# Reordering of the SSD unit steps on ScalarE and VectorE between panels 36 and 52: mask, segments, exponent, decay product

A Trainium2 kernel in raw Bass, reviewed for correctness before it was run.

## The reference

~~~python
import math
import jax, jax.numpy as jnp
from jax import lax
import numpy as np
D_MODEL = 1024
BATCH = 1
SEQ = 512
DEPTH = 2
CHUNK = 64
N_MIXERS = 2
N_SSD_LAYERS = (DEPTH + 1) // 2
N_SWA_LAYERS = DEPTH // 2
EPS = 1e-6
D_FF = 4 * D_MODEL
SSD_HEAD_DIM = 64
SSD_INNER = (3 * D_MODEL) // 2
SSD_HEADS = SSD_INNER // SSD_HEAD_DIM
SSD_GROUPS = 4
SSD_STATE = 128
SSD_CONV = 4
SSD_GN = SSD_GROUPS * SSD_STATE
SSD_CONV_DIM = SSD_INNER + 2 * SSD_GN
SSD_IN = SSD_INNER + SSD_CONV_DIM + SSD_HEADS
SWA_HEAD_DIM = 64
SWA_Q_HEADS = D_MODEL // SWA_HEAD_DIM
SWA_KV_HEADS = 4
SWA_WINDOW = 128
SWA_WINDOW_CHUNKS = SWA_WINDOW // CHUNK
SWA_Q_WIDTH = SWA_Q_HEADS * SWA_HEAD_DIM
SWA_KV_WIDTH = SWA_KV_HEADS * SWA_HEAD_DIM
SWA_IN = SWA_Q_WIDTH + 2 * SWA_KV_WIDTH
MEM_TOKENS = 256
MEM_HEADS = 4
MEM_HEAD_DIM = 128
MEM_WIDTH = MEM_HEADS * MEM_HEAD_DIM
REL_BUCKETS = 32
REL_MAX_DIST = 128
kernel_name = "hybrid_ssd_swa_sink_memxattn_trunk"
def rmsnorm(x, g):
    xf = x.astype(jnp.float32)
    y = xf * lax.rsqrt(jnp.mean(xf * xf, axis=-1, keepdims=True) + EPS)
    return (y * g.astype(jnp.float32)).astype(x.dtype)
def causal_depthwise_conv(x, w, b):
    k = w.shape[0]
    c = x.shape[-1]
    y = lax.conv_general_dilated(x, w[:, None, :].astype(x.dtype), window_strides=(1,),
                                 padding=[(k - 1, 0)],
                                 dimension_numbers=("NWC", "WIO", "NWC"),
                                 feature_group_count=c)
    return y + b.astype(x.dtype)
def ssd_chunked_scan(xh, dt, A, Bm, Cm):
    b, s = xh.shape[:2]
    nc = s // CHUNK
    r = SSD_HEADS // SSD_GROUPS
    f32 = jnp.float32
    X = (xh.astype(f32) * dt[..., None]).reshape(b, nc, CHUNK, SSD_GROUPS, r, SSD_HEAD_DIM)
    dA = (dt * A).reshape(b, nc, CHUNK, SSD_GROUPS, r)
    Bc = Bm.astype(f32).reshape(b, nc, CHUNK, SSD_GROUPS, SSD_STATE)
    Cc = Cm.astype(f32).reshape(b, nc, CHUNK, SSD_GROUPS, SSD_STATE)
    cs = jnp.cumsum(dA, axis=2)
    causal = jnp.tril(jnp.ones((CHUNK, CHUNK), dtype=bool))[None, None, :, :, None, None]
    seg = cs[:, :, :, None] - cs[:, :, None, :]
    Lmat = jnp.exp(jnp.where(causal, seg, -jnp.inf))
    CB = jnp.einsum("bclgn,bcsgn->bclsg", Cc, Bc)
    y_diag = jnp.einsum("bclsgr,bcsgrp->bclgrp", CB[..., None] * Lmat, X)
    decay_states = jnp.exp(cs[:, :, -1:] - cs)
    states = jnp.einsum("bclgn,bclgrp->bcgrpn", Bc, X * decay_states[..., None])
    chunk_decay = jnp.exp(cs[:, :, -1])
    def step(h, inp):
        dec, st = inp
        return dec[..., None, None] * h + st, h
    h0 = jnp.zeros((b, SSD_GROUPS, r, SSD_HEAD_DIM, SSD_STATE), f32)
    _, prev = lax.scan(step, h0, (jnp.moveaxis(chunk_decay, 1, 0), jnp.moveaxis(states, 1, 0)))
    prev = jnp.moveaxis(prev, 0, 1)
    y_off = jnp.einsum("bclgn,bcgrpn->bclgrp", Cc, prev) * jnp.exp(cs)[..., None]
    return (y_diag + y_off).reshape(b, s, SSD_HEADS, SSD_HEAD_DIM)
def ssd_mixer(zxbcdt, conv_w, conv_b, dt_bias, A_log, D_skip, gate_norm):
    b, s = zxbcdt.shape[:2]
    z = zxbcdt[..., :SSD_INNER]
    xBC = zxbcdt[..., SSD_INNER:SSD_INNER + SSD_CONV_DIM]
    dt_raw = zxbcdt[..., SSD_INNER + SSD_CONV_DIM:]
    xBC = jax.nn.silu(causal_depthwise_conv(xBC, conv_w, conv_b))
    xh = xBC[..., :SSD_INNER].reshape(b, s, SSD_HEADS, SSD_HEAD_DIM)
    Bm = xBC[..., SSD_INNER:SSD_INNER + SSD_GN].reshape(b, s, SSD_GROUPS, SSD_STATE)
    Cm = xBC[..., SSD_INNER + SSD_GN:].reshape(b, s, SSD_GROUPS, SSD_STATE)
    dt = jax.nn.softplus((dt_raw + dt_bias).astype(jnp.float32))
    A = -jnp.exp(A_log.astype(jnp.float32))
    y = ssd_chunked_scan(xh, dt, A, Bm, Cm)
    y = y + D_skip.astype(jnp.float32)[:, None] * xh.astype(jnp.float32)
    y = y.reshape(b, s, SSD_INNER) * jax.nn.silu(z.astype(jnp.float32))
    yg = y.reshape(b, s, SSD_GROUPS, SSD_INNER // SSD_GROUPS)
    yg = yg * lax.rsqrt(jnp.mean(yg * yg, axis=-1, keepdims=True) + EPS)
    y = yg.reshape(b, s, SSD_INNER) * gate_norm.astype(jnp.float32)
    return y.astype(zxbcdt.dtype)
def t5_bucket(rel):
    nb = REL_BUCKETS // 2
    max_exact = nb // 2
    base = jnp.where(rel > 0, nb, 0)
    n = jnp.abs(rel)
    large = max_exact + (jnp.log(jnp.maximum(n, 1).astype(jnp.float32) / max_exact)
                         / math.log(REL_MAX_DIST / max_exact) * (nb - max_exact)).astype(jnp.int32)
    large = jnp.minimum(large, nb - 1)
    return base + jnp.where(n < max_exact, n, large)
def swa_sink_attention(q, k, v, sinks, rel_bias):
    b, s = q.shape[:2]
    nc = s // CHUNK
    g = SWA_Q_HEADS // SWA_KV_HEADS
    band = SWA_WINDOW_CHUNKS * CHUNK
    pad = band - CHUNK
    qb = q.reshape(b, nc, CHUNK, SWA_KV_HEADS, g, SWA_HEAD_DIM)
    kp = jnp.pad(k, ((0, 0), (pad, 0), (0, 0), (0, 0)))
    vp = jnp.pad(v, ((0, 0), (pad, 0), (0, 0), (0, 0)))
    kb = jnp.concatenate([kp[:, w * CHUNK:w * CHUNK + s].reshape(b, nc, CHUNK, SWA_KV_HEADS, SWA_HEAD_DIM)
                          for w in range(SWA_WINDOW_CHUNKS)], axis=2)
    vb = jnp.concatenate([vp[:, w * CHUNK:w * CHUNK + s].reshape(b, nc, CHUNK, SWA_KV_HEADS, SWA_HEAD_DIM)
                          for w in range(SWA_WINDOW_CHUNKS)], axis=2)
    scores = jnp.einsum("bcqkgd,bcjkd->bkgcqj", qb, kb,
                        preferred_element_type=jnp.float32) * (SWA_HEAD_DIM ** -0.5)
    qi = jnp.arange(CHUNK)[:, None]
    kj = jnp.arange(band)[None, :]
    bucket = t5_bucket((kj - pad) - qi)
    bias = jnp.transpose(rel_bias.astype(jnp.float32)[bucket], (2, 0, 1))
    scores = scores + bias.reshape(SWA_KV_HEADS, g, CHUNK, band)[None, :, :, None]
    key_pos = jnp.arange(nc)[:, None] * CHUNK - pad + jnp.arange(band)[None, :]
    valid = (key_pos >= 0)[None, None, None, :, None, :]
    scores = jnp.where(valid, scores, -jnp.inf)
    sink = sinks.astype(jnp.float32).reshape(1, SWA_KV_HEADS, g, 1, 1, 1)
    m = jnp.maximum(jnp.max(scores, axis=-1, keepdims=True), sink)
    p = jnp.exp(scores - m)
    denom = jnp.sum(p, axis=-1, keepdims=True) + jnp.exp(sink - m)
    p = (p / denom).astype(v.dtype)
    out = jnp.einsum("bkgcqj,bcjkd->bcqkgd", p, vb)
    return out.reshape(b, s, SWA_Q_WIDTH)
def memory_cross_attention(q_flat, mem_kv):
    b, s = q_flat.shape[:2]
    q = q_flat.reshape(b, s, MEM_HEADS, MEM_HEAD_DIM)
    mk = mem_kv[..., :MEM_WIDTH].reshape(b, -1, MEM_HEADS, MEM_HEAD_DIM)
    mv = mem_kv[..., MEM_WIDTH:].reshape(b, -1, MEM_HEADS, MEM_HEAD_DIM)
    sc = jnp.einsum("bshd,bmhd->bhsm", q, mk, preferred_element_type=jnp.float32) * (MEM_HEAD_DIM ** -0.5)
    p = jax.nn.softmax(sc, axis=-1).astype(mv.dtype)
    return jnp.einsum("bhsm,bmhd->bshd", p, mv).reshape(b, s, MEM_WIDTH)
def squared_relu_mlp(u, w_up, w_down):
    return jnp.square(jax.nn.relu(u @ w_up)) @ w_down
def setup_inputs(seed: int = 0) -> dict:
    key = jax.random.key(seed)
    ks = jax.random.split(key, 32)
    f32 = jnp.float32
    def nrm(k, shape, scale):
        return jax.random.normal(k, shape, f32) * scale
    def gain(k, shape):
        return 1.0 + 0.02 * jax.random.normal(k, shape, f32)
    dt0 = jnp.exp(jax.random.uniform(ks[5], (N_SSD_LAYERS, SSD_HEADS), f32,
                                     math.log(1e-3), math.log(1e-1)))
    return {
        "x": nrm(ks[0], (BATCH, SEQ, D_MODEL), 1.0),
        "mem": nrm(ks[1], (BATCH, MEM_TOKENS, D_MODEL), 1.0),
        "ssd_w_in": nrm(ks[2], (N_SSD_LAYERS, D_MODEL, SSD_IN + MEM_WIDTH), D_MODEL ** -0.5),
        "ssd_conv_w": nrm(ks[3], (N_SSD_LAYERS, SSD_CONV, SSD_CONV_DIM), SSD_CONV ** -0.5),
        "ssd_conv_b": nrm(ks[4], (N_SSD_LAYERS, SSD_CONV_DIM), 0.02),
        "ssd_dt_bias": dt0 + jnp.log(-jnp.expm1(-dt0)),
        "ssd_A_log": jnp.log(jax.random.uniform(ks[6], (N_SSD_LAYERS, SSD_HEADS), f32, 1.0, 16.0)),
        "ssd_D": gain(ks[7], (N_SSD_LAYERS, SSD_HEADS)),
        "ssd_gate_norm": gain(ks[8], (N_SSD_LAYERS, SSD_INNER)),
        "ssd_w_out": nrm(ks[9], (N_SSD_LAYERS, SSD_INNER + MEM_WIDTH, D_MODEL), (SSD_INNER + MEM_WIDTH) ** -0.5),
        "swa_w_in": nrm(ks[10], (N_SWA_LAYERS, D_MODEL, SWA_IN + MEM_WIDTH), D_MODEL ** -0.5),
        "swa_sinks": nrm(ks[11], (N_SWA_LAYERS, SWA_Q_HEADS), 0.5),
        "swa_w_out": nrm(ks[12], (N_SWA_LAYERS, SWA_Q_WIDTH + MEM_WIDTH, D_MODEL), (SWA_Q_WIDTH + MEM_WIDTH) ** -0.5),
        "rel_bias": nrm(ks[13], (REL_BUCKETS, SWA_Q_HEADS), 0.5),
        "mem_norm": gain(ks[14], (DEPTH, D_MODEL)),
        "w_mem_kv": nrm(ks[15], (DEPTH, D_MODEL, 2 * MEM_WIDTH), D_MODEL ** -0.5),
        "norm_mix_pre": gain(ks[16], (DEPTH, D_MODEL)),
        "norm_mix_post": gain(ks[17], (DEPTH, D_MODEL)),
        "norm_mlp_pre": gain(ks[18], (DEPTH, D_MODEL)),
        "norm_mlp_post": gain(ks[19], (DEPTH, D_MODEL)),
        "w_up": nrm(ks[20], (DEPTH, D_MODEL, D_FF), D_MODEL ** -0.5),
        "w_down": nrm(ks[21], (DEPTH, D_FF, D_MODEL), D_FF ** -0.5),
    }
def reference(x, mem, ssd_w_in, ssd_conv_w, ssd_conv_b, ssd_dt_bias, ssd_A_log, ssd_D,
              ssd_gate_norm, ssd_w_out, swa_w_in, swa_sinks, swa_w_out, rel_bias,
              mem_norm, w_mem_kv, norm_mix_pre, norm_mix_post, norm_mlp_pre, norm_mlp_post,
              w_up, w_down):
    b, s = x.shape[:2]
    h = x
    for i in range(DEPTH):
        j = i // N_MIXERS
        mem_kv = rmsnorm(mem, mem_norm[i]) @ w_mem_kv[i]
        u = rmsnorm(h, norm_mix_pre[i])
        if i % N_MIXERS == 0:
            proj = u @ ssd_w_in[j]
            y_mix = ssd_mixer(proj[..., :SSD_IN], ssd_conv_w[j], ssd_conv_b[j], ssd_dt_bias[j],
                              ssd_A_log[j], ssd_D[j], ssd_gate_norm[j])
            y_mem = memory_cross_attention(proj[..., SSD_IN:], mem_kv)
            w_out = ssd_w_out[j]
        else:
            proj = u @ swa_w_in[j]
            q = proj[..., :SWA_Q_WIDTH].reshape(b, s, SWA_Q_HEADS, SWA_HEAD_DIM)
            k = proj[..., SWA_Q_WIDTH:SWA_Q_WIDTH + SWA_KV_WIDTH].reshape(b, s, SWA_KV_HEADS, SWA_HEAD_DIM)
            v = proj[..., SWA_Q_WIDTH + SWA_KV_WIDTH:SWA_IN].reshape(b, s, SWA_KV_HEADS, SWA_HEAD_DIM)
            y_mix = swa_sink_attention(q, k, v, swa_sinks[j], rel_bias)
            y_mem = memory_cross_attention(proj[..., SWA_IN:], mem_kv)
            w_out = swa_w_out[j]
        mixed = jnp.concatenate([y_mix, y_mem], axis=-1) @ w_out
        h = h + rmsnorm(mixed, norm_mix_post[i])
        f = squared_relu_mlp(rmsnorm(h, norm_mlp_pre[i]), w_up[i], w_down[i])
        h = h + rmsnorm(f, norm_mlp_post[i])
    return h
_drawn_inputs = setup_inputs
def setup_inputs(seed=0):
    import zlib
    import numpy as np
    out = dict(_drawn_inputs(seed))
    spreads = {}
    factors = {'ssd_D': 30.753,
     'ssd_gate_norm': 3.814,
     'swa_sinks': 26.293,
     'mem_norm': 8.0,
     'norm_mix_post': 3.111,
     'norm_mlp_pre': 3.383,
     'norm_mlp_post': 3.557,
     'rel_bias': 8.0}
    for name, (base, spread) in spreads.items():
        noise = np.random.default_rng([zlib.crc32(name.encode()), seed]).standard_normal(out[name].shape)
        drawn = base * np.exp(spread * noise) if base else spread * noise
        out[name] = __import__('jax').numpy.asarray(drawn.astype(out[name].dtype))
    for name, factor in factors.items():
        out[name] = (out[name] * factor).astype(out[name].dtype)
    return out
~~~

## The kernel before

This version passed the check below.

Parts that the change does not touch are left out, as marked.

~~~python
import math
from contextlib import ExitStack
import numpy as np
import concourse.bass as bass
from concourse import mybir
F32 = mybir.dt.float32
F32R = mybir.dt.float32r
ALU = mybir.AluOpType
ACT = mybir.ActivationFunctionType
AX = mybir.AxisListType
P = 128
T, D, FF, M = 512, 1024, 4096, 256
KT, NT, MT = D // P, T // P, M // P
EPS = 1e-6
HD, SH, SG, SR = 64, 24, 4, 6
SI = SH * HD
XBC = SI + 2 * SG * P
TAPS = 4
C_DT, C_QM0 = SI + XBC, SI + XBC + SH
QH, KVH, CH = 16, 4, 64
NCH = T // CH
MH = 4
NBUCKET, REL = 32, 192
LOOK = 3
WARM = 14
B_GRP = (0, 3, 5, 7)
B_C = 1
B_Z = (2, 4, 6)
G_Z = 3
B_Q0, N_Q0 = 8, 8
B_MEM, N_MEM = 9, 9
B_W0, N_W0 = 13, 13
B_F0, N_F0 = 17, 15
B_KV, N_KV = 33, 27
B_QA, N_QA = 34, 28
B_QB, N_QB = 35, 29
B_Q1, N_Q1 = 36, 30
B_W1, N_W1 = 37, 31
B_F1, N_F1 = 40, 33
N_PANELS = 4 * (B_F1 + 16)
ARENA = 211968
U_AT = 93
POOL = 83456
R_RAW, R_ABS, R_E, R_1E, R_LN, R_E1, R_T, R_Q, R_DT, R_DA, R_CS, R_AFT, R_TOT, R_A = range(14)
R_SUM, R_AFTDT = R_E, R_1E
U_MEM = 8
U0 = [None, 0, 16, 24, 32]
UNITS = NT * SG
UNIT_START = (10, 12, 14, 17, 20, 22, 25, 28, 30, 33, 36, 38, 41, 44, 46, 49)
UNIT_AT = {p: v for v, p in enumerate(UNIT_START)}
CONV_IN = {1: 0, 2: 1, 4: 2, 6: 3, 8: 4}
MEM_AT = {29 + r: r for r in range(4)}
Y0_SLOT = {(44 + f, 0): f for f in range(9)} | {(53, 1): 9, (53, 3): 10, (54, 1): 11}
Y0_LO = Y0_SLOT | {(54, 0): 10}
del Y0_LO[53, 3]
MA_STEP = {(53, 1): 0, (54, 0): 1, (54, 3): 2, (55, 2): 3, (56, 1): 4, (57, 0): 5, (57, 2): 6, (58, 0): 7}
GATE_AT = {36: 0, 39: 1, 43: 2}
def conv_of(g):
    return (0, 2, 3, 4)[g]
def offs(v):
    return 3 * (v // NT) + v % NT
def sts(v):
    return 3 * ((v + NT) // NT - 1) + min((v + NT) % NT + 1, 3)
def decs(v):
    return 2 * (v // NT) + min(v % NT, 2)
def z_blocks_done(g):
    return B_Z[min(g, 2)] + 1
F_W0, F_F0, F_KV, F_QA, F_QB, F_Q1, F_W1, F_F1 = 13, 14, 24, 25, 26, 27, 28, 29
SLOT0 = 4 * B_QB
W_FIRST = 1
W_TURN = {6 + 2 * u: u for u in range(2 * NCH)}
W_LAST = 38
Q_FIRST = 14
Q_OUT = {14: (1, 2), 16: (3,)}
QM_OUT = {30: (0, 1, 2), 32: (3,)}
M_FIRST = (38, 39)
M_TURN = {41 + n: n for n in range(2 * MH)}
M_LAST = 50
def bucket_onehot():
    rel = np.arange(-127, 65)
    n = np.abs(rel)
    f = np.float32
    large = 8 + (np.log(np.maximum(n, 1).astype(f) / f(8)) / f(math.log(16)) * f(8)).astype(np.int32)
    bucket = np.where(rel > 0, 16, 0) + np.where(n < 8, n, np.minimum(large, 15))
    return (np.arange(NBUCKET)[:, None] == bucket[None, :]).astype(f)
def build(nc, a, out):
    ctx = ExitStack()
    with ctx:
        def sem(name):
            return ctx.enter_context(nc.semaphore(name))
        base = (nc.sbuf_base + 31) // 32 * 32
        ctx.enter_context(nc.sbuf_tensor("arena", [P, ARENA // 4], F32))
        pool = base + POOL
        at = [base]
        def put(name, shape, dt=F32, off=None):
            size = int(np.prod(shape[1:])) * 4
            where = at[0] if off is None else pool + int(off * 1024)
            assert where + size <= base + ARENA, name
            if off is None:
                at[0] += (size + 31) // 32 * 32
            return nc.alloc_sbuf_tensor_at(name, shape, dt, offset=where)
        raw = [put(f"raw{i}", [P, 2, 512]) for i in range(2)]
        whi = [put(f"whi{i}", [P, 2, 512], F32R) for i in range(4)]
        wlo = [put(f"wlo{i}", [P, 2, 512], F32R) for i in range(4)]
        ht_at = at[0]
        h = put("h", [P, NT, D])
        kv_at = at[0]
# ... lines 108 to 160 left out
        DI = put("DI", [P, SR, P], F32, 79)
# ... lines 162 to 184 left out
        V = put("V", [P, NT, KVH * CH], F32, 8)
# ... lines 186 to 206 left out
        G = [ctx.enter_context(nc.psum_tensor(f"G{i}", [P, 512], F32)) for i in range(4)]
        X = [ctx.enter_context(nc.psum_tensor(f"X{i}", [P, 512], F32)) for i in range(4)]
        BM = [X[0], X[2], X[1], X[3]]
        U_BANK = [(G[0], G[1]), (G[2], G[3]), (G[0], G[1]), (X[2], X[3])]
        N_F = (N_F0, N_F1)
        N_OUT = (N_W0, N_F0 + 10, N_W1, N_F1 + 10)
        F_DOWN = (F_W0, F_F0 + 9, F_W1, F_F1 + 9)
        E_OUT = (4 * B_W0 + 8, 4 * B_F0 + 56, 4 * B_W1 + 6, 4 * B_F1 + 56)
        E_NORM = (4 * B_W0 + 16, 4 * B_F0 + 64, 4 * B_W1 + 12, 4 * B_F1 + 64)
# ... lines 216 to 266 left out
        skew = nc.dram_tensor("bias_rows", (QH, CH * REL), F32, kind="Internal").ap()
        cs_rows = nc.dram_tensor("cs_rows", (UNITS, SR * P), F32, kind="Internal").ap()
# ... lines 269 to 275 left out
        def _(sp):
# ... lines 277 to 297 left out
            def rows_behind(p):
                if p == 12:
                    for v in range(2):
                        load_rows(v)
                elif p in UNIT_AT and p > 12:
                    load_rows(UNIT_AT[p])
            x_of_tile = a["x"][0].rearrange("(t p) d -> t p d", p=P)
            for t in range(NT):
# ... lines 306 to 317 left out
            for n in range(4):
                one[B_MEM + n] = view(a["w_mem_kv"][n // 2], 0, 2)[:, n % 2]
            for blk in range(1, B_W0):
                for q in range(4):
# ... lines 322 to 432 left out
        def _(act):
# ... lines 434 to 436 left out
            def hi(blk, q):
# ... lines 438 to 442 left out
                if not (isinstance(blk, int) and blk == 0):
                    act.wait_ge(panel_done, 4 * blk + q - 3)
                if isinstance(blk, int) and B_MEM <= blk < B_W0:
                    for k in range(2):
                        gain = g_mem[(blk - B_MEM) // 2][:, 2 * q + k:2 * q + k + 1]
                        part = act.activation(whi[q][:, k, :], raw[q % 2][:, k, :], ACT.Copy, scale=gain)
                    part.then_inc(hi_done, 1)
# ... lines 450 to 468 left out
            def mem_copy(i, j, part):
                n = 2 * i + j
                if j == 0:
                    for b in (2 * part, 2 * part + 1):
                        group_ready(act, N_MEM + n, 4 * (B_MEM + n) + 4, b)
                        act.activation(memKT[i][:, b, :], G[b][:, 0:M], ACT.Copy).then_inc(bank_free[b], 1)
                else:
                    t = part
                    group_ready(act, N_MEM + n, 4 * (B_MEM + n) + 4, 2 * t + 1)
                    for x in range(2):
                        act.activation(memV[i][:, t, M * x:M * x + M], G[t][:, M * x:M * x + M],
# ... lines 480 to 506 left out
            def memory_exp(i, mp, B, n):
# ... lines 508 to 510 left out
                for t in range(2):
                    j = 2 * n + t
                    act.activation(mp[n % 2][:, t, :], B[n % 2][:, M * t:M * t + M], ACT.Exp,
                                   bias=msum[:, 1, j:j + 1], accum_out=msum[:, 2, j:j + 1]).then_inc(ma_exp, 1)
            def memory_step(i, mp, mpT, yh, B, n, next_panel):
                h, tp = divmod(n, 2)
                if n + 1 < 2 * MH:
                    memory_exp(i, mp, B, n + 1)
                if next_panel is not None:
                    ahead(*next_panel)
                act.wait_ge(ma_tr, 8 * i + n + 1)
                act.activation(mpT[h % 2][:, :, 256 * tp:256 * tp + 256],
# ... lines 523 to 544 left out
            def conv_tanh(o, b0):
                if b0 == 2:
                    act.wait_ge(xbc_done, 4 * o + 2)
                for b in (b0, b0 + 1):
                    act.wait_ge(conv_ready, 4 * o + b + 1)
                    act.activation(tanh[b % 2][:, :], conv[b][:, :], ACT.Tanh).then_inc(x_tanh, 1)
            def unit_exp(v):
                act.wait_ge(s_seg, v + 1)
                act.activation(csrow[v % 3][:, :, :], csrow[v % 3][:, :, :], ACT.Exp).then_inc(s_exp, 1)
# ... lines 554 to 570 left out
                g, c = divmod(v, NT)
                act.wait_ge(s_gated, v + 1)
                if v >= 1:
                    act.wait_ge(s_gsq, v)
                act.activation(ysq[:, :], sz_t[:, c, 384 * g:384 * g + 384], ACT.Square,
                               accum_out=gsum[:, 0, v:v + 1]).then_inc(s_gsq, 1)
            def gate_sqrt(v0, v1):
                act.wait_ge(s_gsq, v1)
                act.activation(gsum[:, 1, v0:v1], gsum[:, 0, v0:v1], ACT.Sqrt, bias=eps[:, 0:1],
                               scale=SG / SI).then_inc(gate_root, 1)
            def first_steps(blk, q):
                if (blk, q) == (0, 0):
                    for i, name in enumerate(("ssd_dt_bias", "ssd_A_log", "ssd_D")):
                        act.dma_start(bcast[:, i, :], a[name].to_broadcast([P, SH])).then_inc(bc_in, 16)
                    act.dma_start(rb[:, :], a["rel_bias"]).then_inc(rel_in, 16)
                    act.dma_start(onehot[:, :], a["onehot"]).then_inc(rel_in, 16)
                elif (blk, q) == (0, 1):
                    act.wait_ge(dtw_in, 16)
                    act.activation(dthi, dtw[:, :, :], ACT.Copy).then_inc(dthi_done, 1)
                elif (blk, q) == (1, 0):
                    act.wait_ge(dt_mm, 1)
                    act.activation(dtT[:, :], X[1][0:2 * SH, :], ACT.Copy).then_inc(dt_copied, 1)
                    act.wait_ge(bc_in, 48)
                    act.activation(small[:, R_A, 0:SH], bcast[:, 1, :], ACT.Exp).then_inc(dt_act, 1)
                    act.wait_ge(dt_dve, 2)
                    act.activation(small[:, R_E, :], small[:, R_ABS, :], ACT.Exp, scale=-1.0).then_inc(dt_act, 1)
                    act.wait_ge(dt_dve, 3)
                    act.activation(small[:, R_LN, :], small[:, R_1E, :], ACT.Ln).then_inc(dt_act, 1)
                elif (blk, q) == (1, 2):
                    act.wait_ge(cs_mm, 3)
                    act.activation(small[:, R_SUM, :], X[1][:, 0:NT * SH], ACT.Copy).then_inc(cs_raw, 1)
                    act.activation(small[:, R_CS:R_TOT + 1, :],
                                   X[1][:, 0:3 * NT * SH].rearrange("p (a n) -> p a n", a=3),
                                   ACT.Exp).then_inc(cs_exp, 1)
                elif (blk, q) == (1, 3):
                    act.wait_ge(cs_tr, 1)
                    act.activation(csT[:, :], X[2][0:NT * SH, 0:P], ACT.Copy).then_inc(cs_turned, 1)
                    act.wait_ge(cs_turned, 1)
                    act.dma_start(cs_rows.rearrange("u (h l) -> (u h) l", l=P), csT[:, :]).then_inc(cs_out, 16)
                elif (blk, q) == (2, 0):
                    act.wait_ge(rel_mm, 1)
                    act.activation(rel_t[:, :], X[3][0:QH, 256:256 + REL], ACT.Copy).then_inc(rel_sb, 1)
                elif (blk, q) == (4, 2):
                    act.wait_ge(rel_sb, 1)
                    act.dma_start(skew.rearrange("h (q r) -> h q r", r=REL),
                                  rel_t[:, :].unsqueeze(1).to_broadcast([QH, CH, REL])).then_inc(rel_out, 16)
                    act.dma_start(sink_row[:, :], a["swa_sinks"].to_broadcast([P, QH])).then_inc(sink_in, 16)
            def panel(p, next_panel=None):
                v = UNIT_AT.get(p - 3)
                if v is not None:
                    gate_square(v)
                if p in MEM_AT:
                    mem_hi(MEM_AT[p])
                f = Y0_SLOT.get((p, 0))
                if f is not None and f < 9:
                    y0_hi(f)
                if p == 35:
                    gate_sqrt(0, 8)
                elif p == 42:
                    gate_sqrt(8, 12)
                if next_panel is not None and p % 4 == 3:
                    mem_copy(*divmod(p // 4 - B_MEM, 2), 0)
                v = UNIT_AT.get(p - 1)
                if v is not None:
                    unit_off(v)
                v = UNIT_AT.get(p)
                ahead_of_hi = v is not None and v % NT == 0
                if ahead_of_hi:
                    unit_turned(v)
                if next_panel is not None:
                    i, j = divmod(p // 4 - B_MEM, 2)
                    ahead(*next_panel)
                    if p % 4 == 3:
                        mem_copy(i, j, 1)
                if v is not None:
                    if not ahead_of_hi:
                        unit_turned(v)
                    unit_exp(v)
            def y0_hi(f):
                act.wait_ge(y_tr, f + 1)
                act.activation(y0hi[f][:, :], X[3][:, :], ACT.Copy, scale=g_gate[:, f:f + 1]).then_inc(y_hi, 1)
            for blk in range(B_W0):
                o = CONV_IN.get(blk)
                for q in range(4):
                    if blk < B_MEM:
                        ahead(blk, (q,))
                    first_steps(blk, q)
                    if o is not None and q in (1, 2):
                        conv_tanh(o, 2 * q - 2)
                    panel(4 * blk + q, None if blk < B_MEM else (blk, (q,)))
                if blk in B_Z:
                    z_out(B_Z.index(blk))
                elif blk < B_Q0:
                    conv_out(CONV_IN[blk + 1], blk)
                elif blk == B_Q0:
                    act.wait_ge(xbc_done, 20)
                    for b in range(4):
                        group_ready(act, N_Q0, 4 * B_Q0 + 4, b)
                        act.activation(qmT0[:, b, :], G[b][:, :], ACT.Copy,
                                       scale=float(P) ** -0.5).then_inc(bank_free[b], 1)
            def mixer_out_panel(q):
                todo = (B_W0 + q // 4, (q % 4,))
                if q == 0:
                    ahead(*todo)
                    todo = None
                    panel(4 * B_W0)
                    gate_sqrt(12, 16)
                    act.wait_ge(rel_out, 16)
                    memory_exp(0, mp0, BM, 0)
                for b in range(4):
                    n = MA_STEP.get((4 * B_W0 + q, b))
                    if n is not None:
                        memory_step(0, mp0, mpT0, ymhi0, BM, n, todo)
                        todo = None
                    f = Y0_SLOT.get((4 * B_W0 + q, b))
                    if f is not None and f >= 9:
                        y0_hi(f)
                if todo is not None:
                    ahead(*todo)
                if q == 6:
                    memory_out(0, ymhi0, BM, MH - 1)
            def bias_rows():
                act.wait_ge(ma_s, 2 * MH)
                act.wait_ge(rel_out, 16)
                rowsv = skew[:, CH - 1:CH - 1 + CH * (REL - 1)].rearrange("(r s) (q n) -> s q r n", s=2, n=REL - 1)
                for s in range(2):
                    act.dma_start(bias[CH * s:CH * s + CH, :, :], rowsv[s][:, :, 0:P]).then_inc(bias_in, 16)
            def first_squares(m, src):
                for t in range(NT):
                    if m % 2 == 0:
                        group_ready(act, N_OUT[m], E_OUT[m], t)
# ... lines 702 to 853 left out
            def attention_panel(blk, q):
# ... lines 855 to 859 left out
                for slot in range(first, first + 4):
                    u = W_TURN.get(slot)
                    if slot == W_FIRST:
                        w_exp(0)
                    elif u is not None and u + 1 < 2 * NCH:
                        w_exp(u + 1)
                    if u is not None:
# ... lines 867 to 869 left out
                        if todo is not None:
                            ahead(*todo)
                            todo = None
                    for b in Q_OUT.get(slot, ()):
                        queries(N_QB, B_QB, 1, b)
                    for b in QM_OUT.get(slot, ()):
                        memory_queries(b)
                    if slot == W_LAST:
                        w_out(NCH - 1)
                    if slot == M_FIRST[0]:
                        memory_exp(1, mp1, X, 0)
                    n = M_TURN.get(slot)
                    if n is not None:
                        memory_step(1, mp1, mpT1, ymhi1, X, n, todo)
# ... lines 884 to 899 left out
        def _(dve):
# ... lines 901 to 905 left out
            def lo(blk, q):
                if isinstance(blk, int) and 4 * blk + q >= N_PANELS:
                    return
                dve.wait_ge(hi_done, 4 * blk + q + 1)
                if isinstance(blk, int) and B_MEM <= blk < B_W0:
                    for k in range(2):
                        gain = g_mem[(blk - B_MEM) // 2][:, 2 * q + k:2 * q + k + 1]
                        part = dve.scalar_tensor_tensor(out=wlo[q][:, k, :], in0=raw[q % 2][:, k, :], scalar=gain,
                                                        in1=whi[q][:, k, :].bitcast(F32), op0=ALU.mult,
# ... lines 915 to 991 left out
                dt_link(dve.scalar_tensor_tensor(out=row(R_DT), in0=row(R_RAW), scalar=0.0, in1=row(R_Q),
                                                 op0=ALU.max, op1=ALU.add))
                dt_link(dve.scalar_tensor_tensor(out=by_tile(R_DA), in0=by_tile(R_DT), scalar=-1.0,
                                                 in1=head_row(small[:, R_A, 0:SH]), op0=ALU.mult, op1=ALU.mult))
            def maxima(i, B, n):
                j = 2 * n
                dve.wait_ge(ma_s, 8 * i + n + 1)
                link(dve.tensor_reduce(msum[:, 0, j:j + 2], B[n % 2][:, :].rearrange("p (t n) -> p t n", t=2),
                                       AX.X, ALU.max))
                dve.tensor_scalar(msum[:, 1, j:j + 2], msum[:, 0, j:j + 2], -1.0, None, ALU.mult).then_inc(ma_neg, 1)
            def memory_lo(i, yh, yl, B, h):
                dve.wait_ge(ma_hi, 4 * i + h + 1)
                dve.tensor_tensor(yl[:, h, :], B[3][:, :], yh[:, h, :].bitcast(F32), ALU.subtract).then_inc(ma_lo, 1)
            def memory_step(i, mp, yh, yl, B, n, next_panel):
                h, tp = divmod(n, 2)
                j = 2 * n
                if n + 1 < 2 * MH:
                    maxima(i, B, n + 1)
                dve.wait_ge(ma_exp, 16 * i + 2 * n + 2)
                link(dve.reciprocal(msum[:, 3, j:j + 2], msum[:, 2, j:j + 2]))
                dve.tensor_tensor(mp[tp][:, :, :], mp[tp][:, :, :],
                                  msum[:, 3, j:j + 2].unsqueeze(2).to_broadcast([P, 2, M]), ALU.mult).then_inc(ma_p, 1)
                if next_panel is not None:
                    ahead(*next_panel)
                if tp == 1 and h >= 1:
                    memory_lo(i, yh, yl, B, h - 1)
            def z_out(j, banks):
                for b in banks:
                    dve.wait_ge(z_tanh, 4 * j + b + 1)
                    dve.scalar_tensor_tensor(out=sz[:, b, j, :], in0=tanh[b % 2][:, :], scalar=1.0,
                                             in1=G[b][:, :], op0=ALU.add, op1=ALU.mult).then_inc(bank_free[b], 1)
            def convolve_pair(o, b0, n):
                for b in (b0, b0 + 1):
                    dve.wait_ge(bank_free[b], n + 1)
                for x, w in enumerate((2, 1, 0)):
                    for b in (b0, b0 + 1):
                        ch = channels(o)[b]
                        if x > 0:
                            dve.wait_ge(conv_step, 8 * o + 2 * b0 + 2 * x + b - b0 - 1)
                        c = conv[b][:, TAPS - 1 - w:]
                        dve.scalar_tensor_tensor(out=c, in0=xconv[o][:, b, 0:T - (TAPS - 1 - w)],
                                                 scalar=conv_w[:, w, ch:ch + 1], in1=c, op0=ALU.mult,
                                                 op1=ALU.add).then_inc(conv_ready if w == 0 else conv_step, 1)
            def silu_pair(o, b0):
                for b in (b0, b0 + 1):
                    dve.wait_ge(x_tanh, 4 * o + b + 1)
                    dve.scalar_tensor_tensor(out=xconv[o][:, b, :], in0=tanh[b % 2][:, :], scalar=1.0,
                                             in1=conv[b][:, :], op0=ALU.add, op1=ALU.mult).then_inc(xbc_done, 1)
            def unit_masked(v):
                if v >= 1:
                    dve.wait_ge(s_k, v)
                dve.wait_ge(s_cb, v + 1)
                dve.tensor_tensor(CBm[:, :], X[2][:, 384:512], upper[:, :], ALU.mult).then_inc(s_cbm, 1)
            def unit_within(v):
                g, c = divmod(v, NT)
                dve.wait_ge(s_cbm, v + 1)
                if v >= 1:
                    dve.wait_ge(s_m, v)
                dve.wait_ge(s_di, g + 1)
                for h in range(SR):
                    x = SH * c + SR * g + h
                    k = dve.scalar_tensor_tensor(out=Kseg[:, h, :], in0=CBm[:, :], scalar=small[:, R_DT, x:x + 1],
                                                 in1=DI[:, h, :], op0=ALU.mult, op1=ALU.add)
                k.then_inc(s_k, 1)
                dve.wait_ge(s_k, v + 1)
                dve.wait_ge(s_exp, v + 1)
                dve.tensor_tensor(csrow[v % 3][:, :, :], csrow[v % 3][:, :, :], Kseg[:, :, :],
                                  ALU.mult).then_inc(s_m, 1)
            def unit_state(v):
                g, c = divmod(v, NT)
                if c == NT - 1:
                    return
                new = X[2][:, 0:384].rearrange("p (h d) -> p h d", d=HD)
                dve.wait_ge(s_st, sts(v))
                if c == 0:
                    if g > 0:
                        dve.wait_ge(s_off, offs(v - 1))
                    dve.tensor_copy(state[:, :, :], new).then_inc(s_state, 1)
                else:
                    dve.wait_ge(s_decayed, decs(v))
                    dve.tensor_tensor(state[:, :, :], new, state[:, :, :], ALU.add).then_inc(s_state, 1)
            def unit_gate(v):
                g, c = divmod(v, NT)
                zv = sz_t[:, c, 384 * g:384 * g + 384]
                y = X[1][:, 0:384]
                dve.wait_ge(bank_free[c], z_blocks_done(g))
                dve.wait_ge(s_y, v + 1)
                if c > 0:
                    dve.wait_ge(s_offread, offs(v))
                    dve.wait_ge(s_gated, v)
                    link(dve.tensor_tensor(yacc[:, :], y, yoff[:, :], ALU.add))
                    y = yacc[:, :]
                dve.scalar_tensor_tensor(out=zv, in0=y, scalar=0.5, in1=zv, op0=ALU.mult,
                                         op1=ALU.mult).then_inc(s_gated, 1)
            def gate_scale(g, n=0):
                if g != 1:
                    v0, v1 = {0: (0, 8), 2: (8, 12), 3: (12, 16)}[g]
                    dve.wait_ge(gate_root, max(g, 1))
                    link(dve.reciprocal(gsum[:, 1, v0:v1], gsum[:, 1, v0:v1]))
                for c in range(NT):
                    v = NT * g + c
                    zv = sz_t[:, c, 384 * g:384 * g + 384]
                    dve.tensor_scalar(zv, zv, gsum[:, 1, v:v + 1], None, ALU.mult).then_inc(gate_done, 1)
            def y0_lo(f):
                dve.wait_ge(y_hi, f + 1)
                dve.scalar_tensor_tensor(out=y0lo[f][:, :], in0=X[3][:, :], scalar=g_gate[:, f:f + 1],
                                         in1=y0hi[f][:, :].bitcast(F32), op0=ALU.mult,
                                         op1=ALU.subtract).then_inc(y_lo, 1)
            def first_steps(blk, q):
                if (blk, q) == (0, 1):
                    dve.wait_ge(dthi_done, 1)
                    dve.tensor_tensor(dtlo, dtw[:, :, :], dthi.bitcast(F32), ALU.subtract).then_inc(dtlo_done, 1)
                    dve.tensor_tensor(pair[:, :], ident[0:2 * SH, 0:SH], ident[0:2 * SH, SH:2 * SH],
                                      ALU.add).then_inc(pair_done, 1)
                elif (blk, q) == (1, 0):
                    softplus()
                elif (blk, q) == (1, 3):
                    dve.wait_ge(cs_exp, 1)
                    dve.tensor_tensor(row(R_AFTDT), row(R_AFT), row(R_DT), ALU.mult).then_inc(aftdt_done, 1)
            def panel(p, next_panel=None, silu=None):
                f = Y0_SLOT.get((p, 0))
                if f is not None and f < 9:
                    y0_lo(f)
                if p in MEM_AT:
                    mem_lo(MEM_AT[p])
                v = UNIT_AT.get(p - 1)
                if v is not None:
                    unit_within(v)
                if silu is not None:
                    silu_pair(*silu)
                if p % 4 == 3 and p // 4 in B_Z:
                    z_out(B_Z.index(p // 4), (0, 1))
                if v is not None:
                    unit_state(v)
                v = UNIT_AT.get(p - 2)
                if v is not None:
                    unit_gate(v)
                if p in GATE_AT:
                    gate_scale(GATE_AT[p])
                v = UNIT_AT.get(p)
                ahead_of_lo = next_panel is not None and v is not None and v % NT == 0
                if ahead_of_lo:
                    unit_masked(v)
                if next_panel is not None:
                    ahead(*next_panel)
                if v is not None and not ahead_of_lo:
                    unit_masked(v)
            for blk in range(B_W0):
                o = CONV_IN.get(blk)
                for q in range(4):
                    if blk < B_MEM:
                        ahead(blk, (q,))
                    first_steps(blk, q)
                    if o is not None:
                        if q < 2:
                            convolve_pair(o, 2 * q, blk - 1)
                        if q == 1:
                            silu_pair(o, 0)
                    panel(4 * blk + q, None if blk < B_MEM else (blk, (q,)),
                          (o, 2) if o is not None and q == 2 else None)
                if blk in B_Z:
                    z_out(B_Z.index(blk), (2, 3))
            def mixer_out_panel(q):
                todo = (B_W0 + q // 4, (q % 4,))
                if q == 0:
                    ahead(*todo)
                    todo = None
                    panel(4 * B_W0)
                    maxima(0, BM, 0)
                    gate_scale(3)
                for b in range(4):
                    n = MA_STEP.get((4 * B_W0 + q, b))
                    f = Y0_LO.get((4 * B_W0 + q, b))
                    if n is not None:
                        memory_step(0, mp0, ymhi0, ymlo0, BM, n, todo if f is None else None)
                        if f is None:
                            todo = None
                    if f is not None and f >= 9:
                        y0_lo(f)
                        if todo is not None:
                            ahead(*todo)
                            todo = None
                if todo is not None:
                    ahead(*todo)
                if q == 6:
                    memory_lo(0, ymhi0, ymlo0, BM, MH - 1)
            def first_bias(m):
                dve.wait_ge(ss0_done, 4 * m + 4)
                dve.tensor_scalar(stat[:, 1, 4 * m:4 * m + 4], stat[:, 0, 4 * m:4 * m + 4], 1.0 / D, EPS,
                                  ALU.mult, ALU.add).then_inc(bias0_done, 1)
            def gained(m, t):
                c = 4 * m + t
                dve.wait_ge(ss1_done, c + 1)
                if c >= 2:
                    dve.wait_ge(h_done, c - 1)
                dve.tensor_tensor(og[t % 2][:, :], X[t][:, :], g_post[:, 512:1024], ALU.mult).then_inc(og1_done, 1)
            def add_out(m, t):
                c = 4 * m + t
                dve.wait_ge(root_done, c + 1)
                link(dve.reciprocal(stat[:, 4, c:c + 1], stat[:, 3, c:c + 1]))
# ... lines 1192 to 1378 left out
            def attention_panel(blk, q):
# ... lines 1380 to 1384 left out
                for slot in range(first, first + 4):
                    if slot == W_FIRST:
                        w_biased(0)
                        w_maxima(0)
                    u = W_TURN.get(slot)
                    if u is not None:
                        if u + 1 < 2 * NCH:
# ... lines 1392 to 1396 left out
                        if slot == Q_FIRST:
                            queries(N_QB, B_QB, 1, 0)
                        if todo is not None and (u % 2 == 0 or u == 2 * NCH - 1):
                            ahead(*todo)
                            todo = None
                    if slot == W_LAST:
                        w_lo(NCH - 1)
                    if slot == M_FIRST[0]:
                        maxima(1, X, 0)
                    n = M_TURN.get(slot)
                    if n is not None:
                        memory_step(1, mp1, ymhi1, ymlo1, X, n, todo if n % 2 == 0 else None)
# ... lines 1409 to 1423 left out
        def _(pe):
            def gemm(n, blk, panels, form, x_wait, free, q0=0, total=None, after_bank=None, go_on=False,
                     first=False):
                total = total or panels
                for q in range(panels):
                    s = (q0 + q) % 4
# ... lines 1430 to 1722 left out
            def behind_block(blk):
                def after_bank(q, b):
# ... lines 1725 to 1727 left out
                    if b == 0 and p in MEM_AT:
                        mem_turn(MEM_AT[p])
                    if (p, b) in Y0_SLOT:
                        y0_tile(Y0_SLOT[p, b])
                    if b == 1:
                        v = UNIT_AT.get(p - 1)
                        if v is not None:
                            from_state(v)
                        v = UNIT_AT.get(p - 2)
                        if v is not None:
                            outputs(v)
                    elif b == 2:
                        v = UNIT_AT.get(p - 1)
                        if v is not None:
                            to_state(v)
                        v = UNIT_AT.get(p)
                        if v is not None:
                            turn(v)
                    elif b == 3:
                        v = UNIT_AT.get(p)
                        if v is not None:
                            within(v)
# ... lines 1750 to 1752 left out
            for blk in range(B_W0):
# ... lines 1754 to 1757 left out
                else:
                    form = x_still_mem(mhi, mlo) if (blk - B_MEM) % 2 else weights_still(mem_of)
                    ready = u_wait(U_MEM)
                free = bank(blk) if blk > 0 else lambda b: pe.wait_ge(ulo_ready, b + 1)
# ... lines 1762 to 1771 left out
            def y0_behind(q, b):
                p = 4 * B_W0 + q
                if (p, b) == (4 * B_W0, 3):
# ... lines 1775 to 1780 left out
                    memory_scores(0, qmT0, BM, 1)
                n = MA_STEP.get((p, b))
                if n is not None:
                    if n == 0:
# ... lines 1785 to 1787 left out
                    memory_step(0, mp0, mpT0, qmT0, BM, n)
                if (p, b) in Y0_SLOT:
                    y0_tile(Y0_SLOT[p, b])
                if (q, b) == (6, 2):
                    memory_values(0, mpT0, BM, MH - 1)
# ... lines 1793 to 1838 left out
            def w_values(j):
# ... lines 1840 to 1845 left out
                for c in (c0, c0 + 1):
                    w = P if c > 0 else CH
                    vals = V if c % 2 or c == 0 else V2
                    for g in range(2):
                        kv = 2 * hf + g
# ... lines 1851 to 1863 left out
            def attention_behind(blk):
                def after_bank(q, b):
                    slot = 4 * (4 * blk + q - SLOT0) + b
                    if slot == W_FIRST:
                        pe.wait_ge(half_k, 2)
                        pe.wait_ge(half_v, 2)
                        w_scores(0)
                    u = W_TURN.get(slot)
                    if u is not None:
                        if u % 2 == 0 and u >= 2:
# ... lines 1874 to 1884 left out
                    elif slot == M_FIRST[1]:
                        memory_scores(1, qmT1, X, 1)
                    n = M_TURN.get(slot)
                    if n is not None:
                        if n == 0:
# ... lines 1890 to 1915 left out
_INS = ["x", "mem", "ssd_w_in", "ssd_conv_w", "ssd_conv_b", "ssd_dt_bias", "ssd_A_log", "ssd_D",
        "ssd_gate_norm", "ssd_w_out", "swa_w_in", "swa_sinks", "swa_w_out", "rel_bias", "mem_norm",
        "w_mem_kv", "norm_mix_pre", "norm_mix_post", "norm_mlp_pre", "norm_mlp_post", "w_up", "w_down"]
def kernel(**inputs):
# ... lines 1920 to 1925 left out
    aps = {name: nc.dram_tensor(f"in_{name}", v.shape, mybir.dt.from_np(v.dtype), kind="ExternalInput").ap()
           for name, v in given.items()}
    out = nc.dram_tensor("out", (1, T, D), F32, kind="ExternalOutput").ap()
# ... lines 1929 to 1932 left out
~~~

## The change

The change shortens the wait between a unit's masked C·B product and its finished kernel matrix in the panels where memory weights are also split. `unit_within` is divided into `unit_segments` and `unit_decayed`. From block `B_MEM` on, VectorE masks a unit and builds `Kseg` in the unit's own panel, before it splits the next weight panel. For a unit that opens a group it also multiplies by the decay there. On ScalarE, in panels that carry a gated-output tile, the unit's exponent moves behind `y0_hi`, so that bank `X[3]` is released sooner.

~~~diff
--- before.py
+++ after.py
@@ -50,8 +50,9 @@
 UNIT_AT = {p: v for v, p in enumerate(UNIT_START)}
 CONV_IN = {1: 0, 2: 1, 4: 2, 6: 3, 8: 4}
 MEM_AT = {29 + r: r for r in range(4)}
 Y0_SLOT = {(44 + f, 0): f for f in range(9)} | {(53, 1): 9, (53, 3): 10, (54, 1): 11}
+Y0_PANEL = {44 + f: f for f in range(9)}
 Y0_LO = Y0_SLOT | {(54, 0): 10}
 del Y0_LO[53, 3]
 MA_STEP = {(53, 1): 0, (54, 0): 1, (54, 3): 2, (55, 2): 3, (56, 1): 4, (57, 0): 5, (57, 2): 6, (58, 0): 7}
 GATE_AT = {36: 0, 39: 1, 43: 2}
@@ -620,11 +621,12 @@
                 if v is not None:
                     gate_square(v)
                 if p in MEM_AT:
                     mem_hi(MEM_AT[p])
-                f = Y0_SLOT.get((p, 0))
-                if f is not None and f < 9:
-                    y0_hi(f)
+                if p in Y0_PANEL:
+                    y0_hi(Y0_PANEL[p])
+                    if p - 1 in UNIT_AT:
+                        unit_exp(UNIT_AT[p - 1])
                 if p == 35:
                     gate_sqrt(0, 8)
                 elif p == 42:
                     gate_sqrt(8, 12)
@@ -644,9 +646,10 @@
                         mem_copy(i, j, 1)
                 if v is not None:
                     if not ahead_of_hi:
                         unit_turned(v)
-                    unit_exp(v)
+                    if p + 1 not in Y0_PANEL:
+                        unit_exp(v)
             def y0_hi(f):
                 act.wait_ge(y_tr, f + 1)
                 act.activation(y0hi[f][:, :], X[3][:, :], ACT.Copy, scale=g_gate[:, f:f + 1]).then_inc(y_hi, 1)
             for blk in range(B_W0):
@@ -1041,9 +1044,9 @@
                 if v >= 1:
                     dve.wait_ge(s_k, v)
                 dve.wait_ge(s_cb, v + 1)
                 dve.tensor_tensor(CBm[:, :], X[2][:, 384:512], upper[:, :], ALU.mult).then_inc(s_cbm, 1)
-            def unit_within(v):
+            def unit_segments(v):
                 g, c = divmod(v, NT)
                 dve.wait_ge(s_cbm, v + 1)
                 if v >= 1:
                     dve.wait_ge(s_m, v)
@@ -1052,8 +1055,9 @@
                     x = SH * c + SR * g + h
                     k = dve.scalar_tensor_tensor(out=Kseg[:, h, :], in0=CBm[:, :], scalar=small[:, R_DT, x:x + 1],
                                                  in1=DI[:, h, :], op0=ALU.mult, op1=ALU.add)
                 k.then_inc(s_k, 1)
+            def unit_decayed(v):
                 dve.wait_ge(s_k, v + 1)
                 dve.wait_ge(s_exp, v + 1)
                 dve.tensor_tensor(csrow[v % 3][:, :, :], csrow[v % 3][:, :, :], Kseg[:, :, :],
                                   ALU.mult).then_inc(s_m, 1)
@@ -1114,10 +1118,12 @@
                     y0_lo(f)
                 if p in MEM_AT:
                     mem_lo(MEM_AT[p])
                 v = UNIT_AT.get(p - 1)
-                if v is not None:
-                    unit_within(v)
+                if v is not None and p <= 4 * B_MEM:
+                    unit_segments(v)
+                if v is not None and (p <= 4 * B_MEM or v % NT):
+                    unit_decayed(v)
                 if silu is not None:
                     silu_pair(*silu)
                 if p % 4 == 3 and p // 4 in B_Z:
                     z_out(B_Z.index(p // 4), (0, 1))
@@ -1128,15 +1134,16 @@
                     unit_gate(v)
                 if p in GATE_AT:
                     gate_scale(GATE_AT[p])
                 v = UNIT_AT.get(p)
-                ahead_of_lo = next_panel is not None and v is not None and v % NT == 0
-                if ahead_of_lo:
+                if v is not None:
                     unit_masked(v)
+                if v is not None and next_panel is not None:
+                    unit_segments(v)
+                    if v % NT == 0:
+                        unit_decayed(v)
                 if next_panel is not None:
                     ahead(*next_panel)
-                if v is not None and not ahead_of_lo:
-                    unit_masked(v)
             for blk in range(B_W0):
                 o = CONV_IN.get(blk)
                 for q in range(4):
                     if blk < B_MEM:
~~~

## The check

The check is the build for the chip, then a run in the instruction-level simulator with its race detector on. The run must end, and the outputs must be finite and agree with the reference within bounds. The ways it can end:

A. it passes
B. a data race: two accesses to the same memory (SBUF, PSUM or DRAM) that nothing orders, a PSUM bank conflict among them
C. a semaphore race: a wait that different increments can meet, or an increment or clear that is not ordered with a wait and can change what the wait sees
D. deadlock or hang: instructions wait on each other for ever, whether the build finds the cycle, the simulator stops, or the run times out
E. NaN or inf turns up in an output or on the way
F. wrong values: finite, but they differ from the reference by more than the check allows
G. a read of memory that was never written or still holds another tile's data, or an access out of bounds
H. the build refuses the kernel: no space, an operand or instruction that the hardware rules do not allow, or a check of the builder such as low-precision accumulation
I. the chip stops the program with an error

## The review, before the run

**Coverage of units.** A step lost or done twice would be the simplest fault.
- ScalarE: `p + 1 not in Y0_PANEL` drops the exponent for p in 43..51. The units starting there are 13 (44), 14 (46) and 15 (49). `p - 1 in UNIT_AT` restores them at 45, 47 and 50, all in `Y0_PANEL`. Unit 12 (41) keeps its old place. `s_exp` therefore still counts 1..16 in order.
- VectorE segments: units started at p ≤ 33 run at p+1 ≤ 34, under `p <= 4 * B_MEM`. Units 10..15 start at 36, 38, 41, 44, 46 and 49, where `next_panel` is set, and run in their own panel. No unit starts at 35, and panel 36 does not double.
- VectorE decay: units 10, 11, 13, 14 and 15 run at p+1 through `v % NT`. Unit 12 runs at 41 and is skipped at 42.
- Panel 52 has `next_panel` None and no unit at 50, 51 or 52.

**Buffers on VectorE.** Per unit the order remains masked, segments, decayed, state.
- `CBm`: masked(v) waits `s_k >= v`, and segments waits `s_cbm >= v+1`.
- `Kseg`: segments(v) waits `s_m >= v`. The earlier decay is already in program order: decayed(9) at 34 before segments(10) at 36, decayed(12) at 41 before segments(13) at 44, decayed(14) at 47 before segments(15) at 49.
- `DI`: guarded by `s_di >= g+1`. The release through `s_k` only comes earlier.
- `csrow[v % 3]`: decayed waits `s_exp`. Row loads for v+3 must follow the PE read, which still follows `s_m`.
- `X[2]`: the masked read waits `s_cb` and now occurs no later relative to the other VectorE work. No PE guard is removed.

**Lost order.** The masked and segment steps no longer follow lo(p+3) or the next `y0_lo`; they share no memory with either. `y0_hi(1)`, `(3)` and `(6)` no longer follow the exponent. The only visible consumer of that exponent, `unit_decayed`, waits on `s_exp` itself.

**Deadlock, the doubtful place.** VectorE now waits for PE before lo(p+3).
- `s_cb` comes from PE work tied to panel p. PE needs lo(p), lo(p+1) and lo(p+2) for its next panels, all issued by VectorE panel p-1. lo(p+3) is not needed to reach the product.
- Unit 12 is the tightest. VectorE panel 41 waits `s_exp >= 13` before lo(44). ScalarE issues that exponent after hi(44).
- hi(44) needs `panel_done >= 41`, so panel 40 finished. That panel's outputs(11) need decayed(11), done at VectorE 39.
- The raw load for panel 44 reuses slot 0, freed by lo(42), also at VectorE 39.
- The rows for unit 12 appear to be queued behind the load of panel 41, which needs lo(39) from VectorE 36. `csrow[0]` was last used by unit 9, read by PE at panel 35.
- Nothing visible in this chain needs lo(44).
- Unit 13: exp(13) waits behind `y0_hi(1)`, fed by PE at (45, 0). VectorE runs `y0_lo(1)` and then decayed(13), the same order. lo(45) was done at VectorE 42.
- Unit 14: exp(14) precedes the panel-47 `mem_copy`, so the evacuation wait does not hold it.
- Unit 15: `y0_hi(6)` needs gate_scale(2), done at VectorE 43.

**Builder and numerics.** No shape, dtype, operand or address changes. `unit_within` has no remaining visible call. The arithmetic and its order per unit are identical. No new uninitialised read arises.

**Least trust.** The least trusted place is `unit_decayed(12)` in panel 41, because the producers of `s_seg` and `s_di` are not shown. A cycle would require one of them to wait for work behind lo(44), such as the rows of unit 14. The earlier version gives no sign of that.

Chances: A 0.89, B 0.03, C 0.01, D 0.05, E 0.003, F 0.01, G 0.004, H 0.002, I 0.001.

Forecast: A.

## The result

The version passed the check. It also gave the right result on a Trainium2 chip.

## An earlier try

An earlier version of this change failed with a data race:

~~~text
PsumBankConflict: PSUM bank conflict (core 0): DVE READ(X0) and the earlier Activation READ(X0) both use PSUM bank 4, partitions 0-31, and nothing orders them: the earlier instruction is Activation instruction #941 and engine DVE is only synchronized with Activation instructions through #940. Two engines may not access one 2048-byte PSUM bank within the same 32-partition quadrant at the same time, reads included and whether or not their bytes overlap (here partitions 0-127 on Activation and 0-127 on DVE): the bank is one single-ported RAM per partition and the hardware does not arbitrate. On trn2 the NEFF runs to completion and NRT reports TRAINIUM_NC_ERROR_TYPE_PSUM_COLLISION (NRT_EXEC_COMPLETED_WITH_ERR, code 1004), a colliding read can return corrupted data and a colliding Activation or DVE write is mostly dropped; measured for every pairing of a PE write, an Activation read or write and a DVE read or write in one block, clean across quadrants and across banks. Order the two with a semaphore wait, or put them on different banks. (neuron-cc's scheduler fences such pairs, in a pass concourse does not run; Tile serializes the accesses to each PSUM bank.)
[cut]
~~~

From that version to this one:

~~~diff
--- before.py
+++ after.py
@@ -1182,22 +1182,19 @@
                     ahead(*todo)
                 if q == 6:
                     memory_lo(0, ymhi0, ymlo0, BM, MH - 1)
             def first_bias(m):
                 dve.wait_ge(ss0_done, 4 * m + 4)
                 dve.tensor_scalar(stat[:, 1, 4 * m:4 * m + 4], stat[:, 0, 4 * m:4 * m + 4], 1.0 / D, EPS,
                                   ALU.mult, ALU.add).then_inc(bias0_done, 1)
             def gained(m, t):
                 c = 4 * m + t
-                if m == 3:
-                    group_ready(dve, N_OUT[m] + 1, E_NORM[m], t)
-                else:
-                    dve.wait_ge(ss1_done, c + 1)
+                dve.wait_ge(ss1_done, c + 1)
                 if c >= 2:
                     dve.wait_ge(h_done, c - 1)
                 dve.tensor_tensor(og[t % 2][:, :], X[t][:, :], g_post[:, 512:1024], ALU.mult).then_inc(og1_done, 1)
             def add_out(m, t):
                 c = 4 * m + t
                 dve.wait_ge(root_done, c + 1)
                 link(dve.reciprocal(stat[:, 4, c:c + 1], stat[:, 3, c:c + 1]))
                 if m % 2 == 0:
                     dve.wait_ge(bank_free[t], F_DOWN[m] + 1)
~~~

## Which parts matter

Each of these was run through the same check:

- the change without its part at lines 624 to 626 (from `f = Y0_SLOT.get((p, 0))`) of the kernel before: deadlocked ("DeadlockException: Deadlock detected! / simulate(): machine quiescent with 6 timeline(s) still parked — deadlock: /   core 0 I-1131: parked on SemWait { wait: SyncWait { sync_type: semaphore, id: 185, ant_name: Some("s_xread"), wait_mode: sem_ge_imm, wait_value: Some(15), wait_reg: None }, receive_overhead_ns: 8 }")
- the change without its part at lines 648 to 648 (from `unit_exp(v)`) of the kernel before: failed with a data race ("RaceCondition: Single-core race (core 0) / READ(csrow1_111) without proper synchronization with prior op WRITE(csrow1_111) which is Activation instruction #291, but this READ is only synchronized with Activation instructions through #287. / Prior Instruction I-1757 : ACT Activation wait:S[s_seg]>=14 out=[dt.float32@csrow1_111_set:[[768, 128], [1, 768]]] in=[dt.float32@csrow1_111_set:[[768, 128], [1, 768]], 0, 1, 0] func=ActivationFunctionType.Exp  update:S[s_exp]++1")

## Why

The change holds because each moved step still runs exactly once per unit and still waits on its own producer's count.

**ScalarE exponent.** `unit_exp(v)` rewrites `csrow[v % 3]` in place, so one run too few and one run too many are both faults.
- The guard `if p + 1 not in Y0_PANEL:` withholds it at panels 44, 46 and 49, where units 13, 14 and 15 start.
- `unit_exp(UNIT_AT[p - 1])` issues it at panels 45, 47 and 50. Unit 12 stays at panel 41, because 42 is not a key of `Y0_PANEL`.

The two runs with a part left out decide this point.
- **Without the part at lines 624 to 626**, the guard withholds three exponents and nothing replaces them. In code order the last remaining exponent is unit 12's, at ScalarE panel 41. VectorE later reaches `unit_decayed(13)` in panel 45 and waits `s_exp >= 14`. Units 0 to 12 give 13 increments, so that wait never ends. The tool names a wait on `s_xread` for 15 among six parked timelines. The lines for `s_xread` are not printed, so the link to it is inferred.
- **Without the guard at line 648**, the exponent of unit 13 runs twice. The first run raises `s_exp` to 14, and on ScalarE no wait orders the second run, which reads and writes the same rows in place, after the first run's write. The message fits: `csrow1` is slot 13 % 3, and the write waits `s_seg` >= 14.

**VectorE split.** Units 0 to 9 run their segments at the panel after their start, at most 34. Units 10 to 15 run them in their own panel, 36 to 49. The two ranges of units do not overlap, so nothing is doubled. Unit 12 alone is decayed in its own panel, and `v % NT` skips it at panel 42. Decaying it twice would multiply by `Kseg` twice (not run).

**Back-to-back VectorE steps.** From unit 10 on, mask and segments are now adjacent. `dve.wait_ge(s_cbm, v + 1)` orders the `CBm` read, and `dve.wait_ge(s_k, v + 1)` orders the `Kseg` read. The Trainium skill's page "VectorE: DVE Perf Modes" reports stale reads between consecutive instructions with no wait. Reuse is held by `s_k >= v` for `CBm` and `s_m >= v` for `Kseg`.

**Progress at panel 41.** VectorE waits `s_exp >= 13` before it issues lo(44). On ScalarE that exponent stands behind `gate_square(11)`, `unit_turned(12)`, whose body is not printed, and hi(44). `unit_gate(11)` is at VectorE panel 40. hi(44) waits `panel_done` of 41, that is, panels 0 to 40 finished. None of this needs lo(44) in the lines shown.

**Progress at panel 47.** exp(14) now stands behind `gate_square(13)`, which waits `s_gated >= 14`. `unit_gate(13)` is at VectorE panel 46, before `unit_decayed(14)` at 47, so this wait closes no cycle with that decay.

**The earlier try.** Its fault was outside these steps. In `gained`, the case `m == 3` used `group_ready` in place of `dve.wait_ge(ss1_done, c + 1)`. VectorE then read bank `X[t]` with nothing ordering it against ScalarE's read of X0. Two reads of one bank in the same 32-partition quadrant are a conflict too. Restoring the wait is the only difference to the version that passes, so that wait orders the two reads.

**What is not settled.** The producers of `s_seg`, `s_di`, `s_xread` and `ss1_done` are not printed. No run removed a VectorE part, and nothing shows the time gained.

## On a chip

The version also gave the right result on a Trainium2 chip, so the simulator pass is backed by a chip run. That run alone does not prove every timing safe; the order rests on the semaphore waits in the code, and the Trainium skill's page "PSUM — Partial Sum Buffer" says that the hardware does not arbitrate bank conflicts. Speed on the chip is not shown.

## The review in hindsight

The forecast was right. The deciding step was the count of units: "The units starting there are 13 (44), 14 (46) and 15 (49)", restored "at 45, 47 and 50". The two runs with a part left out broke at exactly this pairing, once with the exponent missing and once with it doubled.

The trace of unit 12 before lo(44) was the right deadlock question, and it was rightly marked as depending on producers not shown.

Two steps were looser than they read. Under "Lost order" the review names `y0_hi(1)`, `(3)` and `(6)`, but not `gate_square(13)`, which also moves ahead of exp(14) at panel 47. That wait on `s_gated` can be closed from the printed code: `unit_gate(13)` stands in VectorE panel 46. "The release through `s_k` only comes earlier" for `DI` was stated as fact, although no printed line shows `DI` being released that way. Neither changed the outcome.

## What to carry to other kernels

When a step is moved between loop trips by one guard that withholds it and another that issues it, list the trips of both and check that each unit gets the step exactly once. Here missing exponents ended in deadlock, and a doubled one raced, because nothing ordered the second run on ScalarE after the first run's write of the same rows. When a wait is exchanged for another, check which engine's access the old one ordered: two engines reading one PSUM bank in the same 32-partition quadrant need an order even though neither writes.
